# A change to a kernel

A Trainium2 kernel in raw Bass for eight cores. Each change is traced through the code before it is run; then its result is given, and at the end why.

## The inputs

From the reference program:

~~~python
D_MODEL = 1024
BATCH = 16
SEQ = 4096
DEPTH = 1
GRID_W = 64
CTX_LEN = 256
POOL_WIDTH = 512
POOL_WINDOWS = (2, 4, 8, 16)
POOL_GROUPS = len(POOL_WINDOWS)
POOL_GC = POOL_WIDTH // POOL_GROUPS
N_HEADS = 16
N_KV_HEADS = 4
GROUP = N_HEADS // N_KV_HEADS
HEAD_DIM = 64
ATTN_WIDTH = N_HEADS * HEAD_DIM
KV_WIDTH = N_KV_HEADS * HEAD_DIM
WINDOW = 128
Q_BLOCK = 128
ROPE_BASE = 10000.0
ROPE_AXIS_DIM = HEAD_DIM // 2
EPS = 1e-6
NEG_INF = -1e30
SPLITS = (POOL_WIDTH, POOL_WIDTH, ATTN_WIDTH, KV_WIDTH, KV_WIDTH, ATTN_WIDTH, 2 * D_MODEL)
IN_WIDTH = POOL_WIDTH * 2 + ATTN_WIDTH * 2 + KV_WIDTH * 2 + 2 * D_MODEL
K_OFF = 2 * POOL_WIDTH + ATTN_WIDTH
V_OFF = K_OFF + KV_WIDTH
kernel_name = "hybrid_pool_window_gqa_dit_block"
def setup_inputs(seed: int = 0) -> dict:
    key = jax.random.key(seed)
    ks = jax.random.split(key, 16)
    f32 = jnp.float32
    nrm = lambda k, shp, s: jax.random.normal(k, shp, f32) * s
    return {
        "x": nrm(ks[0], (BATCH, SEQ, D_MODEL), 1.0),
        "c": nrm(ks[1], (BATCH, D_MODEL), 1.0),
        "ctx": nrm(ks[2], (BATCH, CTX_LEN, D_MODEL), 1.0),
        "c_ctx": nrm(ks[3], (D_MODEL,), 1.0),
        "w_mod": nrm(ks[4], (DEPTH, D_MODEL, 3 * D_MODEL), 0.5 * D_MODEL ** -0.5),
        "b_mod": nrm(ks[5], (DEPTH, 3 * D_MODEL), 0.02),
        "norm_pre_g": 1.0 + nrm(ks[6], (DEPTH, D_MODEL), 0.05),
        "norm_post_g": 1.0 + nrm(ks[7], (DEPTH, D_MODEL), 0.05),
        "w_in": nrm(ks[8], (DEPTH, D_MODEL, IN_WIDTH), D_MODEL ** -0.5),
        "pool_w": nrm(ks[9], (DEPTH, POOL_GROUPS, POOL_GC, POOL_GC), POOL_GC ** -0.5),
        "pool_scale": 0.5 + nrm(ks[10], (DEPTH, POOL_WIDTH), 0.1),
        "sink": nrm(ks[11], (DEPTH, N_HEADS), 0.5),
        "w_branch_a": nrm(ks[12], (DEPTH, POOL_WIDTH, D_MODEL), POOL_WIDTH ** -0.5),
        "w_branch_b": nrm(ks[13], (DEPTH, ATTN_WIDTH, D_MODEL), ATTN_WIDTH ** -0.5),
        "w_out": nrm(ks[14], (DEPTH, D_MODEL, D_MODEL), D_MODEL ** -0.5),
    }
~~~

## The kernel

This version passes the check below. Parts that the changes do not touch are left out, as marked.

~~~python
import numpy as np
from contextlib import ExitStack
import concourse.bass as bass
import concourse.mybir as mybir
from concourse.ap import AP
from concourse.bass_utils import run_bass_kernel_spmd
F32 = mybir.dt.float32
BF16 = mybir.dt.bfloat16
AF = mybir.ActivationFunctionType
ALU = mybir.AluOpType
D = 1024
NCORES = 8
BPC = 2
CTX = 256
EPS = 1e-6
BIG = 3.0e38
NWB = 11
POOL_WINDOWS = (2, 4, 8, 16)
def rope_tables(L):
    nt = L // 128
    t = np.arange(L)
    freqs = (10000.0 ** (-np.arange(16, dtype=np.float64) / 16.0)).astype(np.float32)
    out = np.zeros((128, 2, L), np.float64)
    for a, pos in enumerate((t // 64, t % 64)):
        ang = (freqs[:, None] * pos.astype(np.float32)[None, :]).astype(np.float32).astype(np.float64)
        for g in range(4):
            out[32 * g + 16 * a:32 * g + 16 * a + 16, 0] = np.cos(ang)
            out[32 * g + 16 * a:32 * g + 16 * a + 16, 1] = np.sin(ang)
    return np.ascontiguousarray(out.reshape(128, 2, nt, 128).transpose(2, 0, 1, 3).reshape(nt, 128, 256).astype(np.float32))
def edge_tables():
    out = np.ones((2, 4, 8), np.float64)
    for g, w in enumerate(POOL_WINDOWS):
        h = w // 2
        for c in range(8):
            if c < h:
                out[0, g, c] = w / (c + h)
            back = 8 - c
            if back < h:
                out[1, g, c] = w / (back + h)
    return np.ascontiguousarray(np.broadcast_to(out.reshape(1, 64), (128, 64)).astype(np.float32))
def mask_tables():
    p = np.arange(128)[:, None]
    q = np.arange(128)[None, :]
    lo = p < 64
    m = np.zeros((128, 256), np.float32)
    m[:, 0:128] = np.where(np.where(lo, p <= q, q <= p), BIG, 0.0)
    m[:, 128:192] = np.where(lo & (q[:, 0:64] <= p), BIG, 0.0)
    m[:, 192:256] = np.where(~lo & (p <= q[:, 64:128]), BIG, 0.0)
    return m
SEMS = """
# ... lines 51 to 53 left out
sc_th trf_cp es_dn ctx_cp foldA_cp mgT_cp
k_mul q_mul msk_dn va_dn gb_dn ga_dn den_dn rec_dn yb_dn gA_dn gB_dn o_gn o_ev o_st n_ss md_dn ya_p ya_dn
sc_dn row_dn fin_dn end_dn wp_dn mdc_dn foldV_cp gt_dn ybT_cp
mh_dn sc0_dn sel_dn id_dn one_dn k_cmb q_cmb pl_op mg_dn n_rs o_rs xe_dn
c_ld bm_ld gp_ld sk_ld ed_ld gr_ld ps_ld pw_ld mk_ld xw_ld
wm0_ld wm1_ld wm2_ld wm3_ld wm4_ld wm5_ld
# ... lines 60 to 63 left out
def build_program(L):
    NT = L // 128
    TT = BPC * NT
    NR, NV, NH, NS = 4, 3, 4, 4
    FRONT = 3
    nc = bass.Bass("TRN2", target_bir_lowering=False, dynamic_dma_scratch_size=2048)
    def din(name, shape):
        return nc.dram_tensor(name, list(shape), F32, kind="ExternalInput").ap()
# ... lines 72 to 89 left out
    y_d = nc.dram_tensor("y", [BPC, L, D], F32, kind="ExternalOutput").ap()
    ggs_d = nc.dram_tensor("gg_scr", [BPC, D], F32, kind="ExternalOutput").ap()
    es = ExitStack()
    def view(t, off, dims):
        a = t[:]
        return AP(a.tensor, a.offset + off, [[a.ap[0][0], 128]] + [list(d) for d in dims])
    def pview(t, p0, pn, off, dims):
        a = t[p0:p0 + pn]
        return AP(a.tensor, a.offset + off, [[a.ap[0][0], pn]] + [list(d) for d in dims])
    def f32_at(t, off, dims):
        a = t[:].bitcast(F32)
        return AP(a.tensor, a.offset + off, [list(a.ap[0])] + [list(d) for d in dims])
    def bf_at(t, off, dims):
        a = t[:].bitcast(BF16)
        return AP(a.tensor, a.offset + off, [list(a.ap[0])] + [list(d) for d in dims])
    with es:
        S = {n: es.enter_context(nc.semaphore(n)) for n in SEMS}
        def sb(name, shape, dt):
            return es.enter_context(nc.sbuf_tensor("s_" + name, list(shape), dt))
        W = sb("W", [128, NWB, 8, 512], BF16)
# ... lines 110 to 122 left out
        vc = [sb(f"vc{i}", [128, 2, 4, 66], BF16) for i in range(2)]
        xs_ = [sb(f"xt{i}", [128, D], F32) for i in range(2)]
        xr = sb("xr", [128, D], F32)
        ropet = sb("ropet", [128, 2, 128], F32)
        xsb = sb("xsb", [128, D], BF16)
        hT = [sb(f"hT{i}", [128, 8, 128], BF16) for i in range(NH)]
        qT = [sb(f"qT{i}", [128, 2, 4, 128], BF16) for i in range(2)]
        scr = [sb(f"scr{i}", [128, 512], F32) for i in range(NS)]
        ub = sb("ub", [128, 512], F32)
        kTo = sb("kTo", [128, 2, 128], BF16)
        kTp = sb("kTp", [128, NV, 2, 128], BF16)
        Vr = [sb(f"Vr{i}", [128, 4, 66], BF16) for i in range(NV)]
        VA = sb("VA", [128, 4, 66], BF16)
        XW = NR * 128 + 16
# ... lines 137 to 143 left out
        PT = sb("PT", [128, 5, 4, 512], BF16)
# ... lines 145 to 147 left out
        ybT = sb("ybT", [128, 8, 128], BF16)
        mg = sb("mg", [128, D], BF16)
        mgT = sb("mgT", [128, 8, 128], BF16)
        small = sb("small", [128, 48], F32)
        pb = [es.enter_context(nc.psum_tensor(f"pb{i}", [128, 512], F32)) for i in range(8)]
        pbT = [t[:].bitcast(BF16) for t in pb]
        sinkb, cT, sc, mT, bmodT, gpreT = [xr[:, a:b] for a, b in ((0, 16), (16, 48), (48, 304), (304, 368), (368, 392), (392, 400))]
        scv = view(xr, 48, [[32, 8], [1, 4]])
        cTv = view(xr, 16, [[4, 8], [1, 4]])
        CT = [hTc, ybT[:]]
        STAGE = [f32_at(PT, 2048, [[1, D]]), f32_at(PT, 3072, [[1, D]]), f32_at(Wa, 0, [[1, D]]), f32_at(Wa, 1024, [[1, D]])]
        WM = [f32_at(wmf[0], 0, [[512, 8], [1, 512]]), f32_at(wmf[1], 0, [[512, 8], [1, 512]]),
              f32_at(W, 7 * 2048, [[512, 8], [1, 512]]), f32_at(W, 9 * 2048, [[512, 8], [1, 512]])]
        WM += WM[:2]
        def rope_at(t, x, n):
            if t in (1, 2):
                return f32_at(mgT, (t - 1) * 256 + x * 128, [[0, n], [1, 128]])
            return f32_at(ropet, x * 128, [[0, n], [1, 128]])
        def xpv(off, g0, ng, n):
            return view(xp, g0 * XW + off, [[XW, ng], [1, n]])
        def khalf(t, h):
            return ((t + 1 - h) % NV) * 256 + 64 * h
        SCB = [[0, 1, 2, 3], [6, 7, 0, 1], [5, 6, 7, 0], [3, 4, 5, 6], [1, 2, 3, 4]]
        BKV, BGM, BA, BO, BXA, BQ, BB, BPV, BGA, BGB = 4, [5, 2, 6, 2], [2, 7], [3, 4], 1, [7, 0], [5, 4], [0, 1, 3, 0], 5, [6, 7]
        BTX, BTY, BTM = 1, 3, 1
        BMOD, BFIN, BTRF, BCTX, BFOLD, BGATE = [0, 1, 4, 7], [2, 5, 0, 2], [3, 6, 1, 5, 0, 3], [3, 4, 2, 5], [6, 7, 0, 1, 2, 3, 4, 5], [0, 1]
        def bxa(t):
            return 2 if t == 1 else 7 if t == 0 else BXA
        def bkv(t):
            return 6 if t == 0 else BKV
        def ba(t, rd):
            return 3 if t == TT - 1 and rd == 0 else BA[rd]
        def bq(t, i):
            return [1, 4][i] if t == 0 else BQ[i]
        OWN, CTX0, NEAR, FAR, CTX1 = range(5)
        def ends(t):
            return t % NT == 0, t % NT == NT - 1
        def pl_cnt(t):
            return 4 * (t + 1) + sum(4 for u in range(t + 1) if u % NT in (0, NT - 1))
        ONES = [t for t in range(1, TT) if any(u >= 0 and u % NT in (0, NT - 1) and (u - 1) % NV == t % NV and u < t <= u + 2 for u in (t - 1, t - 2))]
        ONES = [t for t in ONES if (t - 2) % NT in (0, NT - 1)]
        def one_cnt(t):
            return 5 + sum(1 for u in ONES if u <= t)
        def xe_cnt(t):
            return sum((1 if u % NR == NR - 1 and (u + 1) % NT else 0) + (1 if u % NR == 0 else 0) for u in range(t + 1))
        def pe_program(pe):
            def tok(out, h, blk, c0, n):
                for k in range(8):
                    ins = pe.matmul(out=out, lhsT=h[:, k, :], rhs=W[:, blk, k, c0:c0 + n], start=(k == 0), stop=(k == 7))
                return ins
            def feat(bank, h, blk, nch, first=None):
                for c in range(nch):
                    for k in range(8):
                        if first is not None and c == 0:
                            pe.wait_ge(S["md_dn"], first + k + 1)
                        ins = pe.matmul(out=bank[:, c * 128:(c + 1) * 128], lhsT=W[:, blk, k, c * 128:(c + 1) * 128], rhs=h[:, k, :], start=(k == 0), stop=(k == 7))
                return ins
            def turn(out, src, ks=range(8)):
                for k in ks:
                    ins = pe.transpose(out=out[:, k * 128:(k + 1) * 128], in_=src[:, k * 128:(k + 1) * 128], identity=ident[:])
                return ins
            def mod_mm(blk):
                bank = pb[BMOD[blk] if blk < 4 else BGATE[blk - 4]]
                for k in range(8):
                    for j in range(4):
                        ins = pe.matmul(out=bank[32 * j:32 * j + 32, 0:128], lhsT=sc[:, k * 32:(k + 1) * 32], rhs=WM[blk][:, k, j * 128:(j + 1) * 128],
                                        start=(k == 0), stop=(k == 7))
                return ins
            def fin(blk):
                pe.wait_ge(S["row_dn"], blk + 1)
                pe.matmul(out=pb[BFIN[blk]][:, blk * 16:(blk + 1) * 16], lhsT=scr[blk % 2][:, 0:128], rhs=view(sel, 0, [[1, 16]]),
                          start=True, stop=True).then_inc(S["fin_mm"], 1)
            def turn_front(i, n):
                pe.wait_ge(S["n_sc"], n + 1)
                turn(pbT[BTRF[i]], xsb).then_inc(S["trf_mm"], 1)
            def ctx_kv(i, j):
                pe.wait_ge(S["mdc_dn"], 8 * (i + 1))
                h = CT[j]
                bank = pb[BCTX[i]]
                feat(bank, h, 0, 2)
                tok(bank[:, 256:512], h, 0, 256, 256).then_inc(S["ctx_mm"], 1)
            def kv(t):
                h = hT[t % NH]
                if t > 1:
                    pe.wait_ge(S["md_dn"], 8 * (t + 1))
                bank = pb[bkv(t)]
                feat(bank, h, 0, 2, first=8 * t if t < 2 else None)
                tok(bank[:, 256:512], h, 0, 256, 256).then_inc(S["kv_mm"], 1)
            def xa(t):
                feat(pb[bxa(t)], hT[t % NH], 1, 4).then_inc(S["xa_mm"], 1)
            def q(t, i):
                feat(pb[bq(t, i)], hT[t % NH], 2 + i, 4).then_inc(S["q_mm"], 1)
            def gb(t, i):
                tok(pb[BGB[i]][:], hT[t % NH], 4 + i, 0, 512).then_inc(S["gb_mm"], 1)
            def ga(t):
                feat(pb[BGA], hT[t % NH], 6, 4).then_inc(S["ga_mm"], 1)
            def gm(t, i):
                tok(pb[BGM[i]][:], hT[t % NH], 7 + i, 0, 512).then_inc(S["gm_mm"], 1)
            def A(t, rd):
                if rd == 0:
                    pe.wait_ge(S["ya_dn"], t + 1)
                for k in range(4):
                    ins = pe.matmul(out=pb[ba(t, rd)][:], lhsT=ya[:, k * 128:(k + 1) * 128], rhs=Wa[:, k, rd * 512:(rd + 1) * 512], start=(k == 0), stop=(k == 3))
                ins.then_inc(S["A_mm"], 1)
            def B(t, rd):
                if rd == 0 and t < FRONT:
                    pe.wait_ge(S["ybT_cp"], t + 1)
                elif rd == 0:
                    pe.wait_ge(S["ybT_tr"], 16 * (t - FRONT + 1))
                for k in range(8):
                    ins = pe.matmul(out=pb[BB[rd]][:], lhsT=ybT[:, k, :], rhs=Wb[:, k, rd * 512:(rd + 1) * 512], start=(k == 0), stop=(k == 7))
                ins.then_inc(S["B_mm"], 1)
            def out(t, nb, bank, src):
                for k in range(8):
                    ins = pe.matmul(out=pb[bank][:], lhsT=src[:, k, :], rhs=Wo[:, k, nb * 512:(nb + 1) * 512], start=(k == 0), stop=(k == 7))
                ins.then_inc(S["o_mm"], 1)
            def scores(p, v):
# ... lines 265 to 268 left out
                for x in range(2):
                    for g in range(4):
                        bank = pb[SCB[v][g]]
                        halves = None
                        if v == FAR:
                            halves = [(khalf((prev, nxt)[h], h), 64 * h, [[128, 4], [1, 64]], 256) for h in range(2)]
                        elif v == NEAR and (first or last):
                            halves = [(khalf((nxt, prev)[h], h), 0, [[1, 512]], 512) for h in range(2)]
                        if halves:
# ... lines 278 to 280 left out
                        else:
                            if v == OWN:
                                lk = pview(kTo, 32 * g, 32, x * 128, [[1, 128]])
                            elif v == NEAR:
                                lk = pview(kTp, 32 * g, 32, khalf(nxt, 0) + x * 128, [[1, 128]])
                            else:
# ... lines 287 to 290 left out
            def pv(p, g):
                b = (p // NT) % 2
                pe.wait_ge(S["ex_dn"], 20 * p + 16 + g + 1)
                bank = pb[BPV[g]]
                vals = [pview(Vr[p % NV], 0, 128, g * 66, [[1, 65]]), pview(vc[b], 0, 128, g * 66, [[1, 65]]), pview(VA, 0, 128, g * 66, [[1, 65]]),
                        pview(Vr[(p - 1) % NV], 0, 128, g * 66, [[1, 65]]), pview(vc[b], 0, 128, (4 + g) * 66, [[1, 65]])]
                for r in range(4):
                    for v in range(5):
                        ins = pe.matmul(out=bank[:, r * 128:r * 128 + 65], lhsT=PT[:, v, g, r * 128:(r + 1) * 128], rhs=vals[v], start=(v == 0), stop=(v == 4))
                ins.then_inc(S["pv_mm"], 1)
# ... lines 301 to 327 left out
            for k in range(8):
                if k == 0:
                    pe.wait_ge(S["trf_cp"], 2)
                elif k == 1:
                    pe.wait_ge(S["row_dn"], 4)
                elif k == 2:
                    pe.wait_ge(S["fin_dn"], 3)
                elif k == 3:
                    pe.wait_ge(S["trf_cp"], 3)
                elif k == 4:
                    pe.wait_ge(S["fin_dn"], 4)
                elif k == 5:
                    pe.wait_ge(S["ctx_cp"], 2)
                elif k == 6:
                    pe.wait_ge(S["ctx_cp"], 4)
                else:
                    pe.wait_ge(S["trf_cp"], 4)
                for g in range(4):
                    ins = pe.matmul(out=pb[BFOLD[k]][:, g * 128:(g + 1) * 128], lhsT=view(PT, g * 1024 + k * 128, [[1, 128]]), rhs=mg[:, g * 128:(g + 1) * 128],
                                    start=True, stop=True)
                ins.then_inc(S["fold_mm"], 1)
# ... lines 349 to 374 left out
            for p in range(TT):
# ... lines 376 to 380 left out
                else:
# ... lines 382 to 388 left out
                    if p <= 2 and p + 1 < TT:
                        pe.wait_ge(S["md_dn"], 8 * (p + 2))
                pe.wait_ge(S["q_cmb"], 2 * (p + 1))
                pe.wait_ge(S["k_cmb"], 4 * (p + 1))
                scores(p, OWN)
                if P:
                    if p == 0:
                        pe.wait_ge(S["q_mul"], 4)
                    elif p >= 2:
                        pe.wait_ge(S["gB_dn"], 2 * (p - 1))
                    kv(p + 1)
# ... lines 400 to 439 left out
                if G:
                    pe.wait_ge(S["gA_dn"], 2 * (p - 1) + 1)
                    if p == 1:
                        pe.wait_ge(S["w8_ld"], 16)
                    gm(p - 1, 1)
                if O:
                    pe.wait_ge(S["o_gn"], 2 * (p - 2) + 2)
                elif P:
                    pe.wait_ge(S["v_cp"], p + 2)
                    pe.wait_ge(S["k_mul"], p + 2)
# ... lines 450 to 505 left out
                if p in (1, 2):
                    if p == 1:
                        pe.wait_ge(S["md_dn"], 8 * 4)
                    pe.wait_ge(S["mg_dn"], 2 * p)
                    turn(pbT[BTM], mg).then_inc(S["tmg_mm"], 1)
                if P:
                    if G:
                        pe.wait_ge(S["gA_dn"], 2 * (p - 1) + 2)
                    gb(p + 1, 1)
            t = TT - 1
# ... lines 516 to 519 left out
            pe.wait_ge(S["yb_dn"], 4 * TT)
            pe.wait_ge(S["gA_dn"], 2 * t)
            A(t, 0)
            pe.wait_ge(S["gB_dn"], 2 * t)
# ... lines 524 to 529 left out
            B(t, 1)
            pe.wait_ge(S["mg_dn"], 2 * t + 1)
            turn(pbT[0], mg, range(4)).then_inc(S["tmg_mm"], 1)
            pe.wait_ge(S["mgT_tr"], 16 * (t - 1 - FRONT + 2))
            out(t - 1, 0, 3, mgT)
            out(t - 1, 1, 1, mgT)
            pe.wait_ge(S["mg_dn"], 2 * t + 2)
            pe.wait_ge(S["mgT_cp"], 3)
            turn(pbT[0], mg, range(4, 8)).then_inc(S["tmg_mm"], 1)
            pe.wait_ge(S["mgT_cp"], 4)
            out(t, 0, 5, hT[TT % NH])
            out(t, 1, 6, hT[TT % NH])
        def act_program(act):
            def n_sq(n, src):
                act.activation(out=xsb[:], in_=src, func=AF.Square, accum_out=small[:, 0:1]).then_inc(S["n_sq"], 1)
            def n_sc(n, src):
                act.wait_ge(S["n_rs"], n + 1)
                act.activation(out=xsb[:], in_=src, func=AF.Copy, scale=small[:, 2:3]).then_inc(S["n_sc"], 1)
            def turn_front(i, dst):
                act.wait_ge(S["trf_mm"], i + 1)
                act.activation(out=AP(dst.tensor, dst.offset, [list(dst.ap[0]), [1, D]]), in_=pbT[BTRF[i]], func=AF.Copy).then_inc(S["trf_cp"], 1)
            def ctx_kv(i, b, j):
                act.wait_ge(S["ctx_mm"], i + 1)
                act.activation(out=vc[b][:, j, :, 0:64], in_=view(pb[BCTX[i]], 256, [[64, 4], [1, 64]]), func=AF.Copy).then_inc(S["ctx_cp"], 1)
                act.activation(out=kTc[b][:, :, j * 128:(j + 1) * 128], in_=view(pb[BCTX[i]], 0, [[128, 2], [1, 128]]), func=AF.Copy).then_inc(S["ctx_cp"], 1)
            def v(t):
                act.wait_ge(S["kv_mm"], t + 1)
                act.activation(out=Vr[t % NV][:, :, 0:64], in_=view(pb[bkv(t)], 256, [[64, 4], [1, 64]]), func=AF.Copy).then_inc(S["v_cp"], 1)
            def xa(t):
                act.wait_ge(S["xa_mm"], t + 1)
                if t >= 4:
                    act.wait_ge(S["pl_op"], pl_cnt(t - 3))
                act.activation(out=xpv(8 + (t % NR) * 128, 0, 4, 128), in_=view(pb[bxa(t)], 0, [[128, 4], [1, 128]]), func=AF.Copy).then_inc(S["xp_cp"], 1)
            def ex(p, v):
                for g in range(4):
                    act.wait_ge(S["sc_mm"], 20 * p + 4 * v + g + 1)
                    bank = pb[SCB[v][g]]
                    if v == FAR:
                        act.activation(out=view(PT, (v * 4 + g) * 512, [[128, 4], [1, 64]]), in_=view(bank, 0, [[64, 4], [1, 64]]), func=AF.Exp, scale=0.125).then_inc(S["ex_dn"], 1)
                    else:
                        act.activation(out=PT[:, v, g, :], in_=bank[:], func=AF.Exp, scale=0.125).then_inc(S["ex_dn"], 1)
            def tanh(dst, bank):
                return act.activation(out=dst, in_=pb[bank][:], func=AF.Tanh, scale=0.5)
            def gb(t, i):
                act.wait_ge(S["gb_mm"], 2 * t + i + 1)
                if i == 1:
                    act.wait_ge(S["gb_dn"], 2 * t + 1)
                elif t >= 1:
                    act.wait_ge(S["ga_dn"], t)
                tanh(ttmp[:], BGB[i]).then_inc(S["gb_th"], 1)
            def gm(t, i):
                act.wait_ge(S["gm_mm"], 4 * t + i + 1)
                if i >= 2:
                    act.wait_ge(S["gA_dn"] if i == 2 else S["gB_dn"], 2 * t + 1)
                elif t >= 1:
                    act.wait_ge(S["gA_dn"] if i == 0 else S["gB_dn"], 2 * t)
                tanh(Tm[i % 2][:], BGM[i]).then_inc(S["gm_th"], 1)
            def o_sq(t, nb, bank):
                act.wait_ge(S["o_mm"], 2 * t + nb + 1)
                if nb == 0:
                    act.wait_ge(S["gb_dn"], 2 * min(t + 2, TT - 1) + 2)
                    if t >= 1:
                        act.wait_ge(S["o_st"], t)
                act.wait_ge(S["o_sq"], 2 * t + nb) if t or nb else None
                act.activation(out=ttmp[:], in_=pb[bank][:], func=AF.Square, accum_out=small[:, 3 + nb:4 + nb]).then_inc(S["o_sq"], 1)
            act.wait_ge(S["c_ld"], 16)
            act.wait_ge(S["sc0_dn"], 1)
            act.activation(out=scv, in_=cTv, func=AF.Tanh, scale=0.5).then_inc(S["sc_th"], 1)
            act.wait_ge(S["x0_ld"], 16)
            n_sq(0, xs_[0][:])
            n_sc(0, xs_[0][:])
            turn_front(0, hTc)
            act.wait_ge(S["x1_ld"], 16)
            n_sq(1, xs_[1][:])
            n_sc(1, xs_[1][:])
            turn_front(1, ybT[:])
            act.wait_ge(S["st0_ld"], 16)
# ... lines 607 to 635 left out
            for p in range(TT):
# ... lines 637 to 656 left out
                if N2:
                    t = p + 2
                    act.wait_ge(S["x0_ld"] if t % 2 == 0 else S["x1_ld"], 16 * (t // 2 + 1))
                    if t - 1 > FRONT:
                        act.wait_ge(S["hT_tr"], 16 * (t - 1 - FRONT))
                    elif t > 2:
                        act.wait_ge(S["trx_mm"], t - 2)
                    else:
                        act.wait_ge(S["trf_mm"], 6)
                    n_sq(t + 4, xs_[t % 2][:])
                ex(p, CTX1)
                if N2:
                    n_sc(p + 6, xs_[p % 2][:])
                if G:
                    gm(p - 1, 2)
# ... lines 672 to 704 left out
        def dve_program(dve):
            def n_ss(n):
                dve.wait_ge(S["n_sq"], n + 1)
                dve.tensor_scalar_add(out=small[:, 1:2], in0=small[:, 0:1], scalar1=float(D * EPS)).then_inc(S["n_ss"], 1)
            def row(blk):
                dve.wait_ge(S["mod_mm"], blk + 1)
                if blk >= 2:
                    dve.wait_ge(S["fin_mm"], blk - 1)
                dve.tensor_copy(out=scr[blk % 2][:, 0:128], in_=pb[BMOD[blk]][:, 0:128]).then_inc(S["row_dn"], 1)
            def fin(blk):
                dve.wait_ge(S["fin_mm"], blk + 1)
                if blk == 0:
                    dve.wait_ge(S["bm_ld"], 16)
                dve.tensor_tensor(out=view(xr, 304 + blk * 16, [[4, 4], [1, 4]]), in0=view(pb[BFIN[blk]], blk * 16, [[4, 4], [1, 4]]),
                                  in1=view(xr, 368 + blk * 4, [[1, 4], [0, 4]]), op=ALU.add).then_inc(S["fin_dn"], 1)
            def modulate(dst, src, j, sem, ks=range(8)):
                for k in ks:
                    dve.tensor_scalar(out=dst[:, k, :], in0=src(k), scalar1=gs[:, k * 4 + j:k * 4 + j + 1], scalar2=sh[:, k * 4 + j:k * 4 + j + 1],
                                      op0=ALU.mult, op1=ALU.add).then_inc(S[sem], 1)
            def mod_ctx(i, j):
                h = CT[j]
                dve.wait_ge(S["trf_cp"], [1, 2, 5, 6][i])
                modulate(h, lambda k: h[:, k, :], 2, "mdc_dn")
            def kmul(t):
                s = scr[1]
                dve.wait_ge(S["v_cp"], t + 1)
                if t in (1, 2):
                    dve.wait_ge(S["rope1_ld"] if t == 1 else S["rope2_ld"], 16)
                else:
                    dve.wait_ge(S["rope_ld"], 16 * max(1, t - 1))
                if t >= 1:
                    dve.wait_ge(S["q_cmb"], 2 * t)
                bank = pb[bkv(t)]
                dve.tensor_tensor(out=view(s, 0, [[128, 2], [1, 128]]), in0=view(bank, 0, [[128, 2], [1, 128]]), in1=rope_at(t, 0, 2), op=ALU.mult)
                dve.tensor_tensor(out=view(s, 256, [[128, 2], [1, 128]]), in0=view(bank, 128, [[-128, 2], [1, 128]]), in1=rope_at(t, 1, 2), op=ALU.mult).then_inc(S["k_mul"], 1)
            def qmul(t, bank, s, x):
                dve.tensor_tensor(out=view(s, 0, [[128, 4], [1, 128]]), in0=view(pb[bank], 0, [[128, 4], [1, 128]]), in1=rope_at(t, x, 4), op=ALU.mult).then_inc(S["q_mul"], 1)
            def q0(t):
                dve.wait_ge(S["q_mm"], 2 * t + 1)
                if t >= 3:
                    dve.wait_ge(S["mg_dn"], 2 * (t - 2))
                qmul(t, bq(t, 0), scr[0], 0)
                dve.wait_ge(S["k_cmb"], 4 * (t + 1))
                qmul(t, bq(t, 0), scr[1], 1)
            def q1(t):
                dve.wait_ge(S["q_mm"], 2 * t + 2)
                if t >= 3:
                    dve.wait_ge(S["o_ev"], 2 * (t - 2))
                qmul(t, bq(t, 1), scr[2], 1)
                qmul(t, bq(t, 1), scr[3], 0)
            def V_edges(p):
                first, last = ends(p)
                o = (p - 1) % NV
                prev, nxt = Vr[o], Vr[(p + 1) % NV]
                if p >= 1:
                    dve.wait_ge(S["pv_mm"], 4 * p)
                dve.wait_ge(S["one_dn"], one_cnt(min(p + 1, TT - 1)))
                dve.wait_ge(S["v_cp"], min(p + 2, TT))
                def part(t, h):
                    return pview(t, 64 * h, 64, 0, [[1, 264]])
                if first:
                    dve.memset(part(VA, 1), 0.0).then_inc(S["va_dn"], 1)
                else:
                    dve.tensor_copy(out=part(VA, 1), in_=part(prev, 1)).then_inc(S["va_dn"], 1)
                if last:
                    dve.memset(part(VA, 0), 0.0)
                else:
                    dve.tensor_copy(out=part(VA, 0), in_=part(nxt, 0))
                if first:
                    dve.memset(part(prev, 0), 0.0)
                dve.wait_ge(S["va_dn"], 2 * p + 1)
                if last:
                    dve.memset(part(prev, 1), 0.0).then_inc(S["va_dn"], 1)
                else:
                    dve.tensor_copy(out=part(prev, 1), in_=part(nxt, 1)).then_inc(S["va_dn"], 1)
            def mask(v, hh, co, ci, cm, n):
                o = (v * 4 + 2 * hh) * 512
                dve.tensor_tensor(out=view(PT, o + co, [[128, 8], [1, n]]), in0=view(PT, o + ci, [[128, 8], [1, n]]),
                                  in1=view(maskb, cm, [[0, 8], [1, n]]), op=ALU.min).then_inc(S["msk_dn"], 1)
            def gate(tm, bank, dst):
                return dve.scalar_tensor_tensor(out=dst[:], in0=Tm[tm][:], scalar=1.0, in1=pb[bank][:], op0=ALU.add, op1=ALU.mult)
            def gA(t, rd):
                dve.wait_ge(S["A_mm"], 2 * t + rd + 1)
                dve.wait_ge(S["gm_th"], 4 * t + 2 * rd + 1)
                if t or rd:
                    dve.wait_ge(S["mg_dn"], 2 * t + rd)
                gate(0, ba(t, rd), ub).then_inc(S["gA_dn"], 1)
            def gB(t, rd):
                dve.wait_ge(S["B_mm"], 2 * t + rd + 1)
                dve.wait_ge(S["gm_th"], 4 * t + 2 * rd + 2)
                if rd == 0:
                    dve.wait_ge(S["q_cmb"], 2 * min(t + 3, TT))
                gate(1, BB[rd], scr[0] if rd == 0 else scr[2]).then_inc(S["gB_dn"], 1)
            def gain(t, nb, bank, s):
                dve.wait_ge(S["o_sq"], 2 * t + nb + 1)
                if t % NT == 0 and nb == 0:
                    dve.wait_ge(S["gg_ld"], 16 * (t // NT + 1))
                if t < TT - 1 and nb == 0:
                    dve.wait_ge(S["q_cmb"], 2 * min(t + 3, TT))
                if t >= 1 and nb == 0:
                    dve.wait_ge(S["mg_dn"], 2 * t)
                dve.tensor_tensor(out=s[:], in0=pb[bank][:], in1=gg[:, nb * 512:(nb + 1) * 512], op=ALU.mult).then_inc(S["o_gn"], 1)
            def o_st(t):
                dve.wait_ge(S["o_sq"], 2 * t + 2)
                dve.scalar_tensor_tensor(out=small[:, 5:6], in0=small[:, 3:4], scalar=float(D * 16.0 * EPS), in1=small[:, 4:5], op0=ALU.add, op1=ALU.add).then_inc(S["o_st"], 1)
            def o_ev(t, nb, s, dst):
                dve.scalar_tensor_tensor(out=dst[:, nb * 512:(nb + 1) * 512], in0=s[:], scalar=small[:, 6:7], in1=dst[:, nb * 512:(nb + 1) * 512],
                                         op0=ALU.mult, op1=ALU.add).then_inc(S["o_ev"], 1)
            def pv(p, g):
                dve.wait_ge(S["pv_mm"], 4 * p + g + 1)
                ob = pb[BPV[g]]
                dn, rc = 8 + 4 * g, 24 + 4 * g
                dve.tensor_tensor(out=small[:, dn:dn + 4], in0=view(ob, 64, [[128, 4]]), in1=esink[:, 4 * g:4 * g + 4], op=ALU.add).then_inc(S["den_dn"], 1)
                dve.wait_ge(S["den_dn"], 4 * p + g + 1)
                dve.reciprocal(out=small[:, rc:rc + 4], in_=small[:, dn:dn + 4]).then_inc(S["rec_dn"], 1)
                dve.wait_ge(S["rec_dn"], 4 * p + g + 1)
                for r in range(4):
                    co = (4 * g + r) * 64
                    ins = dve.scalar_tensor_tensor(out=yb[:, co:co + 64], in0=ob[:, r * 128:r * 128 + 64], scalar=small[:, rc + r:rc + r + 1], in1=Gb[:, co:co + 64],
                                                   op0=ALU.mult, op1=ALU.mult)
                ins.then_inc(S["yb_dn"], 1)
            def silu(dst, bank):
                return dve.scalar_tensor_tensor(out=dst, in0=ttmp[:], scalar=1.0, in1=pb[bank][:], op0=ALU.add, op1=ALU.mult)
            def gb(t, i):
                dve.wait_ge(S["gb_th"], 2 * t + i + 1)
                if t >= 1:
                    dve.wait_ge(S["yb_dn"], 4 * (t - 1) + 2 * (i + 1))
                silu(Gb[:, i * 512:(i + 1) * 512], BGB[i]).then_inc(S["gb_dn"], 1)
            def gate_row(h):
                o, s = sA[:, h, 0:128], S["gt_dn"]
                dve.wait_ge(S["gate_mm"], h + 1)
                if h == 0:
                    dve.wait_ge(S["gr_ld"], 16)
                dve.tensor_tensor(out=o, in0=pb[BGATE[h]][:, 0:128], in1=ub[:, h * 128:(h + 1) * 128], op=ALU.add).then_inc(s, 1)
                dve.wait_ge(S["gt_dn"], 2 * h + 1)
                dve.scalar_tensor_tensor(out=o, in0=o, scalar=32.0, in1=ub[:, 256 + h * 128:384 + h * 128], op0=ALU.mult, op1=ALU.mult).then_inc(s, 1)
            dve.wait_ge(S["sc_th"], 1)
            dve.scalar_tensor_tensor(out=scv, in0=scv, scalar=1.0, in1=cTv, op0=ALU.add, op1=ALU.mult).then_inc(S["sc_dn"], 1)
            dve.wait_ge(S["sc_dn"], 1)
            dve.tensor_scalar_mul(out=scv, in0=scv, scalar1=0.5).then_inc(S["sc_dn"], 1)
            row(0)
            n_ss(0)
            fin(0)
            row(1)
            n_ss(1)
            fin(1)
            row(2)
            n_ss(2)
            fin(2)
            row(3)
            n_ss(3)
            fin(3)
            dve.wait_ge(S["fin_dn"], 4)
            dve.wait_ge(S["gp_ld"], 16)
            dve.tensor_copy(out=sh[:], in_=mT[:, 0:32])
            dve.scalar_tensor_tensor(out=view(gs, 0, [[4, 8], [1, 4]]), in0=view(xr, 304 + 32, [[4, 8], [1, 4]]), scalar=1.0,
                                     in1=view(xr, 392, [[1, 8], [0, 4]]), op0=ALU.add, op1=ALU.mult).then_inc(S["end_dn"], 1)
            dve.wait_ge(S["end_dn"], 1)
            dve.tensor_scalar_mul(out=gs[:], in0=gs[:], scalar1=32.0).then_inc(S["end_dn"], 1)
            dve.wait_ge(S["ps_ld"], 16)
            dve.wait_ge(S["pw_ld"], 16)
            for g in range(4):
                ins = dve.scalar_tensor_tensor(out=mg[:, g * 128:(g + 1) * 128], in0=scr[3][:, g * 128:(g + 1) * 128], scalar=-1.0 / POOL_WINDOWS[g],
                                               in1=scr[2][:, g * 128:(g + 1) * 128], op0=ALU.mult, op1=ALU.mult)
            ins.then_inc(S["wp_dn"], 1)
            dve.wait_ge(S["end_dn"], 2)
            mod_ctx(0, 0)
# ... lines 872 to 890 left out
            for p in range(TT):
# ... lines 892 to 897 left out
                if O:
                    gain(p - 2, 0, BO[0], scr[2])
                    gain(p - 2, 1, BO[1], scr[3])
                    o_st(p - 2)
                for hh in range(2):
# ... lines 903 to 905 left out
                    mask(NEAR, hh, 0, 0, 0, 128)
                if O:
                    dve.wait_ge(S["o_rs"], p - 1)
                    dve.wait_ge(S["xr_ld"], 16 * (p - 1))
                    o_ev(p - 2, 0, scr[2], xr)
                    o_ev(p - 2, 1, scr[3], xr)
                for hh in range(2):
                    dve.wait_ge(S["ex_dn"], 20 * p + 14 + 2 * hh)
                    mask(FAR, hh, 64, 0, 192, 64)
                    dve.wait_ge(S["msk_dn"], 6 * p + 3 + 2 * hh)
                    mask(FAR, hh, 0, 0, 128, 64)
                if P:
                    q0(p + 1)
                if N2:
                    n_ss(p + 6)
                if P:
                    q1(p + 1)
                if G:
                    gB(p - 1, 0)
                    gA(p - 1, 1)
                if p == 0:
                    dve.wait_ge(S["es_dn"], 1)
                elif p > FRONT:
                    dve.wait_ge(S["ybT_tr"], 16 * (p - FRONT))
                else:
                    dve.wait_ge(S["tyb_mm"], p)
                dve.wait_ge(S["gb_dn"], 2 * p + 2)
                for g in range(4):
                    pv(p, g)
                if G and p > 1:
                    gB(p - 1, 1)
                j = (p + 2) // NT
                if N2 and p + 2 > FRONT:
                    h = hT[(p + 2) % NH]
                    src = lambda k: h[:, k, :]
                    dve.wait_ge(S["hT_tr"], 16 * (p + 2 - FRONT))
                elif N2:
                    h = hT[(p + 2) % NH]
                    src = lambda k: pbT[BTX][:, k * 128:(k + 1) * 128]
                    dve.wait_ge(S["trx_mm"], p + 1)
                if N2:
                    modulate(h, src, j, "md_dn", range(4))
                dve.wait_ge(S["ga_th"], p + 1)
                if G:
                    dve.wait_ge(S["ya_dn"], p)
                silu(Ga[:], BGA).then_inc(S["ga_dn"], 1)
                if N2:
                    modulate(h, src, j, "md_dn", range(4, 6))
                if P:
                    gb(p + 1, 0)
                if p == 1:
                    gB(0, 1)
                if p < FRONT:
                    dve.wait_ge(S["tyb_mm"], p + 1)
                    dve.tensor_copy(out=view(ybT, 0, [[1, 1024]]), in_=pbT[BTY]).then_inc(S["ybT_cp"], 1)
                if N2:
                    modulate(h, src, j, "md_dn", range(6, 8))
                if P:
                    gb(p + 1, 1)
                dve.wait_ge(S["pl_op"], pl_cnt(p))
                if G:
                    dve.wait_ge(S["A_mm"], 2 * p)
                sums = [view(sA, 7, [[1, 128]]), view(sB, 6, [[1, 128]]), view(sA, 2 * 142 + 4, [[1, 128]]), view(sB, 2 * 140, [[1, 128]])]
                for g in range(4):
                    ins = dve.scalar_tensor_tensor(out=ya[:, g * 128:(g + 1) * 128], in0=xpv(8 + (p % NR) * 128, g, 1, 128), scalar=float(POOL_WINDOWS[g]), in1=sums[g],
                                                   op0=ALU.mult, op1=ALU.subtract)
                ins.then_inc(S["ya_p"], 1)
                dve.wait_ge(S["ya_p"], p + 1)
                dve.wait_ge(S["ga_dn"], p + 1)
                dve.tensor_tensor(out=ya[:], in0=ya[:], in1=Ga[:], op=ALU.mult).then_inc(S["ya_dn"], 1)
            t = TT - 1
            gA(t, 0)
            gB(t, 0)
            gA(t, 1)
            gB(t, 1)
            gain(t - 1, 0, 3, scr[3])
            gain(t - 1, 1, 1, scr[1])
            o_st(t - 1)
            dve.wait_ge(S["mg_dn"], 2 * TT)
            gain(t, 0, 5, scr[2])
            dve.wait_ge(S["o_rs"], t)
            dve.wait_ge(S["xr_ld"], 16 * t)
            o_ev(t - 1, 0, scr[3], xr)
            o_ev(t - 1, 1, scr[1], xr)
            o_st(t)
            gain(t, 1, 6, scr[0])
            dve.wait_ge(S["o_rs"], TT)
            dve.wait_ge(S["o_gn"], 2 * TT)
            o_ev(t, 0, scr[2], xs_[t % 2])
            o_ev(t, 1, scr[0], xs_[t % 2])
        def pool_program(pool):
            def cast(dst, src, sem):
                pool.dma_start(out=dst, in_=src).then_inc(S[sem], 16)
            def load_w(blk):
                cast(view(W, blk * 4096, [[1, 4096]]), win_d[blk], f"w{blk}_ld")
            def n_rs(n):
                pool.wait_ge(S["n_ss"], n + 1)
                pool.tensor_tensor(out=small[:, 2:3], in0=small[:, 1:2], in1=mh[:], op=ALU.pow).then_inc(S["n_rs"], 1)
            def o_rs(t):
                pool.wait_ge(S["o_st"], t + 1)
                pool.tensor_tensor(out=small[:, 6:7], in0=small[:, 5:6], in1=mh[:], op=ALU.pow).then_inc(S["o_rs"], 1)
            def kcomb(t):
                s = scr[1]
                if t in ONES:
                    pool.wait_ge(S["pv_mm"], 4 * (t - 1))
                    pool.memset(Vr[t % NV][:, :, 64:66], 1.0).then_inc(S["one_dn"], 1)
                pool.wait_ge(S["k_mul"], t + 1)
                o0, o1 = khalf(t, 0), khalf(t, 1)
                if t >= 2:
                    pool.wait_ge(S["sc_mm"], 20 * (t - 1))
                for x in range(2):
                    pool.tensor_tensor(out=view(kTp, o0 + x * 128, [[o1 - o0, 2], [1, 64]]), in0=view(s, x * 128, [[64, 2], [1, 64]]),
                                       in1=view(s, 256 + x * 128, [[64, 2], [1, 64]]), op=(ALU.subtract if x == 0 else ALU.add)).then_inc(S["k_cmb"], 1)
                if t >= 1:
                    pool.wait_ge(S["sc_mm"], 20 * (t - 1) + 4)
                for x in range(2):
                    pool.tensor_tensor(out=kTo[:, x, :], in0=s[:, x * 128:(x + 1) * 128], in1=s[:, 256 + x * 128:384 + x * 128],
                                       op=(ALU.subtract if x == 0 else ALU.add)).then_inc(S["k_cmb"], 1)
            def qcomb(t):
                qq = qT[t % 2]
                if t >= 2:
                    pool.wait_ge(S["sc_mm"], 20 * (t - 1))
                pool.wait_ge(S["q_mul"], 4 * t + 3)
                pool.tensor_tensor(out=view(qq, 0, [[1, 512]]), in0=scr[0][:], in1=scr[2][:], op=ALU.subtract).then_inc(S["q_cmb"], 1)
                pool.wait_ge(S["q_mul"], 4 * t + 4)
                pool.tensor_tensor(out=view(qq, 512, [[1, 512]]), in0=scr[1][:], in1=scr[3][:], op=ALU.add).then_inc(S["q_cmb"], 1)
            def xedge(t):
                r = t % NR
                if r == NR - 1 and (t + 1) % NT:
                    pool.wait_ge(S["xp_cp"], t + 1)
                    if t >= 4:
                        pool.wait_ge(S["pl_op"], pl_cnt(t - 3))
                    pool.tensor_copy(out=xpv(0, 0, 4, 8), in_=xpv(NR * 128, 0, 4, 8)).then_inc(S["xe_dn"], 1)
                if r == 0:
                    if t >= 4:
                        pool.wait_ge(S["pl_op"], pl_cnt(t - 2))
                    if t % NT:
                        pool.wait_ge(S["xp_cp"], t + 1)
                        pool.tensor_copy(out=xpv(8 + NR * 128, 0, 4, 8), in_=xpv(8, 0, 4, 8)).then_inc(S["xe_dn"], 1)
                    else:
                        pool.memset(xpv(0, 0, 4, 8), 0.0).then_inc(S["xe_dn"], 1)
            def merge(t, rd):
                pool.wait_ge(S["gB_dn"], 2 * t + rd + 1)
                if rd == 0 and t >= FRONT:
                    pool.wait_ge(S["mgT_tr"], 16 * (t - 1 - FRONT + 2))
                elif rd == 0 and t >= 1:
                    pool.wait_ge(S["tmg_mm"], t)
                pool.tensor_tensor(out=mg[:, rd * 512:(rd + 1) * 512], in0=ub[:], in1=(scr[0] if rd == 0 else scr[2])[:], op=ALU.add).then_inc(S["mg_dn"], 1)
            def sums(p):
                first, last = ends(p)
                r = p % NR
                o = 8 + r * 128
                n = pl_cnt(p - 1) if p else 0
                if last:
                    pool.memset(xpv(8 + NR * 128, 0, 4, 8), 0.0).then_inc(S["xe_dn"], 1)
                pool.wait_ge(S["xp_cp"], min(p + 2, TT))
                pool.wait_ge(S["xe_dn"], xe_dn_at(p))
                if p == 0:
                    pool.wait_ge(S["ggs_st"], 128)
                else:
                    pool.wait_ge(S["ya_p"], p)
                def av(g0, ng, off, w):
                    return view(sA, g0 * 142 + off, [[142, ng], [1, w]])
                def bv(g0, ng, off, w):
                    return view(sB, (g0 - 1) * 140 + off, [[140, ng], [1, w]])
                pool.tensor_tensor(out=av(0, 4, 0, 142), in0=xpv(o - 8, 0, 4, 142), in1=xpv(o - 7, 0, 4, 142), op=ALU.add).then_inc(S["pl_op"], 1)
                pool.wait_ge(S["pl_op"], n + 1)
                pool.tensor_tensor(out=bv(1, 3, 0, 140), in0=av(1, 3, 0, 140), in1=av(1, 3, 2, 140), op=ALU.add).then_inc(S["pl_op"], 1)
                pool.wait_ge(S["pl_op"], n + 2)
                pool.tensor_tensor(out=av(2, 2, 0, 136), in0=bv(2, 2, 0, 136), in1=bv(2, 2, 4, 136), op=ALU.add).then_inc(S["pl_op"], 1)
                pool.wait_ge(S["pl_op"], n + 3)
                pool.tensor_tensor(out=bv(3, 1, 0, 128), in0=av(3, 1, 0, 128), in1=av(3, 1, 8, 128), op=ALU.add).then_inc(S["pl_op"], 1)
                if first or last:
                    c0 = 0 if first else 120
                    ends_at = [av(0, 1, 7 + c0, 8), bv(1, 1, 6 + c0, 8), av(2, 1, 4 + c0, 8), bv(3, 1, c0, 8)]
                    pool.wait_ge(S["pl_op"], n + 4)
                    if p == 0:
                        pool.wait_ge(S["ed_ld"], 16)
                    for g in range(4):
                        pool.tensor_tensor(out=ends_at[g], in0=ends_at[g], in1=view(edge, ((0 if first else 1) * 4 + g) * 8, [[8, 1], [1, 8]]), op=ALU.mult).then_inc(S["pl_op"], 1)
            def xe_dn_at(p):
                return xe_cnt(min(p + 1, TT - 1)) + sum(1 for u in range(p + 1) if u % NT == NT - 1)
            pool.memset(mh[:], -0.5).then_inc(S["mh_dn"], 1)
            pool.memset(sc, 0.0).then_inc(S["sc0_dn"], 1)
            pool.memset(sel[:], 0.0).then_inc(S["mh_dn"], 1)
            pool.wait_ge(S["mh_dn"], 2)
            pool.affine_select(out=sel[:], in_=sel[:], pattern=[[-32, 4], [-1, 4]], compare_op=ALU.not_equal, fill=1.0, base=0, channel_multiplier=1).then_inc(S["sel_dn"], 1)
            pool.memset(ident[:], 0.0).then_inc(S["mh_dn"], 1)
            pool.wait_ge(S["mh_dn"], 3)
            pool.affine_select(out=ident[:], in_=ident[:], pattern=[[-1, 128]], compare_op=ALU.not_equal, fill=1.0, base=0, channel_multiplier=1).then_inc(S["id_dn"], 1)
            for j in range(NV):
                pool.memset(Vr[j][:, :, 64:66], 1.0).then_inc(S["one_dn"], 1)
            for j in range(BPC):
                pool.memset(vc[j][:, :, :, 64:66], 1.0).then_inc(S["one_dn"], 1)
            pool.wait_ge(S["wm2_ld"], 16)
            load_w(0)
            cast(view(PT, 0, [[1, 4096]]), wxa_d, "xw_ld")
            load_w(2)
            load_w(3)
            for n in range(4):
                n_rs(n)
            pool.wait_ge(S["mod_mm"], 1)
            pool.dma_start(out=view(wmf[0], 0, [[1, 4096]]), in_=wmod_d[4]).then_inc(S["wm4_ld"], 16)
            pool.wait_ge(S["mod_mm"], 2)
            pool.dma_start(out=view(wmf[1], 0, [[1, 4096]]), in_=wmod_d[5]).then_inc(S["wm5_ld"], 16)
            load_w(4)
            load_w(5)
            load_w(6)
            cast(view(maskb, 0, [[1, 256]]), mask_d, "mk_ld")
            kcomb(0)
            n_rs(4)
            xedge(0)
            n_rs(5)
            qcomb(0)
            pool.wait_ge(S["mod_mm"], 3)
            load_w(7)
            pool.wait_ge(S["n_sc"], 6)
            cast(view(Wa, 0, [[1, 4096]]), wa_d, "wa_ld")
            load_w(8)
            pool.wait_ge(S["gate_mm"], 1)
            cast(bf_at(wmf[0], 0, [[1, 8192]]), wb_d, "wb_ld")
            pool.wait_ge(S["mod_mm"], 4)
            load_w(9)
# ... lines 1129 to 1152 left out
        def sp_program(sp):
            def ld(dst, src, sem):
                sp.dma_start(out=dst, in_=src).then_inc(S[sem], 16)
            def x_at(t):
                return x_d[t // NT, (t % NT) * 128:(t % NT + 1) * 128, :]
            def load_x(t):
                ld(xs_[t % 2][:], x_at(t), "x0_ld" if t % 2 == 0 else "x1_ld")
            ld(cT, cT_d, "c_ld")
            ld(view(wmf[0], 0, [[1, 4096]]), wmod_d[0], "wm0_ld")
# ... lines 1162 to 1164 left out
            for j in range(2):
                ld(xs_[j][:], ctx_d[0, j * 128:(j + 1) * 128, :], f"x{j}_ld")
            ld(f32_at(W, 9 * 2048, [[1, 4096]]), wmod_d[3], "wm3_ld")
            ld(gpreT, gpreT_d, "gp_ld")
            for i in range(2):
                ld(STAGE[i], x_at(i), f"st{i}_ld")
            ld(scr[2][:], pscale_d.partition_broadcast(128), "ps_ld")
            ld(scr[3][:], poolw_d, "pw_ld")
            ld(f32_at(ropet, 0, [[1, 256]]), rope_d[0], "rope_ld")
            for t in (1, 2):
                ld(f32_at(mgT, (t - 1) * 256, [[1, 256]]), rope_d[t % NT], f"rope{t}_ld")
            ld(sinkb, sink_d.partition_broadcast(128), "sk_ld")
            ld(view(edge, 0, [[1, 64]]), edge_d, "ed_ld")
            ld(ub[:], grow_d, "gr_ld")
            sp.wait_ge(S["w0_ld"], 16)
            for j in range(2):
# ... lines 1181 to 1189 left out
            for p in range(TT):
# ... lines 1191 to 1194 left out
                if O:
                    if p >= 3:
                        sp.wait_ge(S["y_st"], 16 * (p - 2))
                    ld(xr[:], x_at(p - 2), "xr_ld")
                if O and (p - 1) % NT == 0:
                    sp.wait_ge(S["o_gn"], 2 * (p - 1))
                    ld(gg[:], ggs_d[1:2, :].partition_broadcast(128), "gg_ld")
                if O:
                    sp.wait_ge(S["o_ev"], 2 * (p - 1))
                    ld(y_d[(p - 2) // NT, ((p - 2) % NT) * 128:((p - 2) % NT + 1) * 128, :], xr[:], "y_st")
                if 1 <= p and N2:
                    sp.wait_ge(S["q_mul"], 4 * (p + 2))
# ... lines 1207 to 1214 left out
                if p >= FRONT:
                    sp.wait_ge(S["yb_dn"], 4 * (p + 1))
                    sp.wait_ge(S["B_mm"], 2 * p)
                    sp.dma_start(out=ybT[:], in_=yb[:], transpose=True).then_inc(S["ybT_tr"], 16)
                    sp.wait_ge(S["mg_dn"], 2 * p)
                    sp.wait_ge(S["o_mm"], 2 * (p - 1))
                    sp.dma_start(out=mgT[:], in_=mg[:], transpose=True).then_inc(S["mgT_tr"], 16)
            t = TT - 1
            sp.wait_ge(S["y_st"], 16 * (t - 1))
            ld(xr[:], x_at(t - 1), "xr_ld")
            sp.wait_ge(S["o_ev"], 2 * t)
            ld(y_d[(t - 1) // NT, ((t - 1) % NT) * 128:((t - 1) % NT + 1) * 128, :], xr[:], "y_st")
            for nb in range(2):
                sp.wait_ge(S["o_ev"], 2 * t + nb + 1)
                ld(y_d[t // NT, (t % NT) * 128:(t % NT + 1) * 128, nb * 512:(nb + 1) * 512], xs_[t % 2][:, nb * 512:(nb + 1) * 512], "yl_st")
            sp.wait_ge(S["y_st"], 16 * t)
            sp.wait_ge(S["yl_st"], 32)
# ... lines 1232 to 1241 left out
    def split_halves(a, nr):
        a = a.reshape(D, 4, nr, 2, 2, 16)
        return a.transpose(0, 4, 2, 1, 3, 5).reshape(D, -1)
# ... lines 1245 to 1254 left out
    def blocks(a):
        n = a.shape[1] // 512
        return f(a.reshape(8, 128, n, 512).transpose(2, 1, 0, 3).reshape(n, 128, 4096))
    def rows(a):
        return f(a.reshape(-1, 128, a.shape[1]).transpose(1, 0, 2).reshape(128, -1))
    def gate_rows(b, g):
        return f(np.concatenate([np.repeat(v.reshape(2, 4, 1, 128)[h], 32, axis=1).reshape(128, 128) for v in (b, g) for h in range(2)], axis=1))
# ... lines 1262 to 1280 left out
_PROGRAMS = {}
# ... lines 1282 to 1292 left out
    for core in range(NCORES):
# ... lines 1294 to 1309 left out
def kernel(**inputs):
    return kernel_impl(**inputs)
~~~

## The check

Each version is built for the chip and then run in the instruction-level simulator with its race detector on. The run must end, and the outputs must be finite and agree with the reference within bounds. A version can fail by a data race, a semaphore race, a deadlock, NaN or inf, wrong values, a read of memory that it has not written, or a refusal by the build. The simulator fills memory that was never written with NaN and refuses most reads of bytes that still belong to an earlier tile. The race detector takes semaphore waits and drains, with what follows from them, as order. Queue order serves between TensorE's matmuls and transposes, except in the row-tile case below; on another engine it does not order a compute instruction's write after an earlier compute instruction's read, whatever the distance. It also counts as data races, when nothing orders them, two engines on one PSUM bank and 32-partition quadrant, reads included; two matmuls from different row tiles of one tiling mode into one bank and quadrant; and two Pool instructions in which different Q7 cores both read or both write the same 16 partitions, the cores being counted from each operand's start partition. A wait on an engine's compute instruction covers its earlier compute instructions. Most reads of SBUF or PSUM bytes last written under another tensor's name are refused, padding included.

## Change 1, to the kernel above

~~~diff
--- before.py
+++ after.py
@@ -786,14 +786,16 @@
             def gA(t, rd):
                 dve.wait_ge(S["A_mm"], 2 * t + rd + 1)
                 dve.wait_ge(S["gm_th"], 4 * t + 2 * rd + 1)
-                if t or rd:
-                    dve.wait_ge(S["mg_dn"], 2 * t + rd)
-                gate(0, ba(t, rd), ub).then_inc(S["gA_dn"], 1)
+                if rd:
+                    dve.wait_ge(S["q_cmb"], 2 * min(t + 3, TT))
+                elif t:
+                    dve.wait_ge(S["mg_dn"], 2 * t)
+                gate(0, ba(t, rd), scr[3] if rd else ub).then_inc(S["gA_dn"], 1)
             def gB(t, rd):
                 dve.wait_ge(S["B_mm"], 2 * t + rd + 1)
                 dve.wait_ge(S["gm_th"], 4 * t + 2 * rd + 2)
                 if rd == 0:
-                    dve.wait_ge(S["q_cmb"], 2 * min(t + 3, TT))
+                    dve.wait_ge(S["q_cmb"], min(2 * t + 5, 2 * TT))
                 gate(1, BB[rd], scr[0] if rd == 0 else scr[2]).then_inc(S["gB_dn"], 1)
             def gain(t, nb, bank, s):
                 dve.wait_ge(S["o_sq"], 2 * t + nb + 1)
@@ -978,21 +980,22 @@
             gB(t, 0)
             gA(t, 1)
             gB(t, 1)
-            gain(t - 1, 0, 3, scr[3])
-            gain(t - 1, 1, 1, scr[1])
+            gain(t - 1, 0, 3, scr[1])
+            dve.wait_ge(S["mg_dn"], 2 * t + 1)
+            gain(t - 1, 1, 1, scr[0])
             o_st(t - 1)
             dve.wait_ge(S["mg_dn"], 2 * TT)
             gain(t, 0, 5, scr[2])
             dve.wait_ge(S["o_rs"], t)
             dve.wait_ge(S["xr_ld"], 16 * t)
-            o_ev(t - 1, 0, scr[3], xr)
-            o_ev(t - 1, 1, scr[1], xr)
+            o_ev(t - 1, 0, scr[1], xr)
+            o_ev(t - 1, 1, scr[0], xr)
             o_st(t)
-            gain(t, 1, 6, scr[0])
+            gain(t, 1, 6, scr[3])
             dve.wait_ge(S["o_rs"], TT)
             dve.wait_ge(S["o_gn"], 2 * TT)
             o_ev(t, 0, scr[2], xs_[t % 2])
-            o_ev(t, 1, scr[0], xs_[t % 2])
+            o_ev(t, 1, scr[3], xs_[t % 2])
         def pool_program(pool):
             def cast(dst, src, sem):
                 pool.dma_start(out=dst, in_=src).then_inc(S[sem], 16)
@@ -1050,7 +1053,7 @@
                     pool.wait_ge(S["mgT_tr"], 16 * (t - 1 - FRONT + 2))
                 elif rd == 0 and t >= 1:
                     pool.wait_ge(S["tmg_mm"], t)
-                pool.tensor_tensor(out=mg[:, rd * 512:(rd + 1) * 512], in0=ub[:], in1=(scr[0] if rd == 0 else scr[2])[:], op=ALU.add).then_inc(S["mg_dn"], 1)
+                pool.tensor_tensor(out=mg[:, rd * 512:(rd + 1) * 512], in0=(scr[3] if rd else ub)[:], in1=(scr[2] if rd else scr[0])[:], op=ALU.add).then_inc(S["mg_dn"], 1)
             def sums(p):
                 first, last = ends(p)
                 r = p % NR
~~~

### Trace

1. The hunks, in order.
 - `gA`: round 1 now writes scr[3] instead of ub, and its wait moves from mg_dn 2t+1 to q_cmb 2·min(t+3,TT). Round 0 keeps ub and mg_dn 2t for t ≥ 1.
 - `gB`: the round 0 wait on q_cmb becomes min(2t+5, 2TT).
 - DVE tail: gain(t-1) goes to scr[1] and scr[0] (was scr[3], scr[1]), with a new wait mg_dn 2t+1 before the second. gain(t,1) goes to scr[3] (was scr[0]), and the o_ev calls follow.
 - `merge`: round 1 reads scr[3]+scr[2]; round 0 still reads ub+scr[0].

2. Operand legality. `gate(0, ba(t, rd), scr[3] ...)` has one PSUM input (bank 7, or 3 in the last round 0), one SBUF input Tm[0] and an F32 [128,512] output. scr[3] has the same shape and dtype as ub. `merge` on Pool reads two SBUF tiles from partition 0, so the cores keep to their own partitions and PSUM is not touched.

3. Does merge(t,1) see the gA write? It waits `gB_dn, 2 * t + rd + 1` = 2t+2, raised by gB(t,1). On DVE the loop has gA(p-1,1) right after gB(p-1,0), and gB(p-1,1) later (after the pv calls, or after gb(p+1,0) at p=1). A wait on an engine's compute instruction covers its earlier compute instructions, so both scr[3] and scr[2] have landed.

4. scr[3] in a middle trip, p=5. DVE order: gain(3,1) writes it, o_ev(3,1) reads it, q1(6) writes it, gA(4,1) writes it. Pool's qcomb(6) reads it between the last two: `in0=scr[1][:], in1=scr[3][:]`, which brings q_cmb to 14. gA(4,1) waits 2·min(7,TT) = 14, exactly that read. That read itself waited for q_mul 28, so the write by q1(6) is behind it too. The write/read pair is closed.

5. Can the wait of 14 block for ever? q1(6) is issued on DVE before gA(4,1), so q_mul 28 needs nothing later from DVE. On Pool, qcomb(6) must come before merge(4,0). The loop order on Pool is in left-out lines, but the old gB(4,0) already waited for 14 and merge(4,0) waits for that gB, so the old pairing could finish only with qcomb(6) ahead. The change leaves Pool's order alone, and no new edge points backwards.

6. scr[3] across trips: merge(4,1) reads it during p=5, and the next writer is gain(4,1) at p=6. Is the read ordered first? gain(4,0), just ahead on DVE, waits o_sq 9; ACT's o_sq(4,0) waits o_mm 9; out(4,0) takes mgT, which SP transposes from mg after `mg_dn, 2 * p` = 10, the count merge(4,1) reaches. The PE wait inside the loop is left out, though the tail shows its form, `mgT_tr, 16 * (t - 1 - FRONT + 2)`. The printed gain(4,0) writes scr[2], another operand of that same merge(4,1), so the chain that protects scr[2] reaches scr[3] through one instruction. q0(7) then waits mg_dn 10 explicitly before q1(7) writes scr[3].

7. First trips. At p=0 there is no gA. At p=1, q1(2) writes scr[3] with no merge before it; gA(0,1) waits q_cmb 6, qcomb(2) complete. At p=2, gain(0,1) has no mg_dn wait of its own, but o_sq(0) follows out(0), whose input comes from `turn(pbT[BTM], mg)` at p=1 after mg_dn 2. q0(3) waits mg_dn 2 as well. Nothing is open in these trips.

8. Last loop trip, p=TT-1: P is false, so no q1 precedes gA(TT-2,1), and q_cmb 2TT may be met long before. Then o_ev(TT-3,1) reads scr[3] and gA(TT-2,1) overwrites it on the same engine. DVE queue order does not order that write after the read. Is there a wait between? After o_ev come the FAR masks: `mask(FAR, hh, 64, ...)` then `wait_ge(S["msk_dn"], 6 * p + 3 + 2 * hh)`. With two NEAR increments per trip, 6p+3 is the increment of the first FAR mask, issued after both o_ev. That wait covers o_ev, so gA starts behind a completed read. The write by gain(TT-3,1) is covered likewise.

9. The weaker gB wait. gB(t,0) writes scr[0]. The qcomb(t+2) read of scr[0] is its first instruction, `in0=scr[0][:], in1=scr[2][:]`, giving q_cmb 2(t+2)+1 = 2t+5. For t=0 that is 5, for t=4 it is 13, and at t=TT-2 and TT-1 it caps at 2TT. Pool alone raises q_cmb, in queue order, with FIFO queues on GpSimdE, so the odd value has one meeting increment. scr[2] is read by the same instruction, so gB(t,1) is safe too.

10. What the removed mg_dn 2t+1 wait served. ub: gA(t,1) no longer writes it; the next writer gA(t+1,0) waits mg_dn 2t+2. scr[0]: the next writer q0(t+3), in trips that have one, waits mg_dn 2(t+1). gA_dn 2t+2 may now rise sooner; its printed PE user in the loop reuses bank 7 in gb(p+1,1), which needs only gA's read finished.

11. Tail, t=TT-1. gA(t,0) waits mg_dn 2t, so merge(t-1,1) has finished with scr[3] and scr[2], and merge(t-1,0) with scr[0]. gB(t,0) may write scr[0]; gA(t,1) may write scr[3]; gB(t,1) may write scr[2].

12. gain(t-1,0) writes scr[1]: it waits q_cmb 2TT, after the last qcomb read; kcomb reads are earlier on Pool. gain(t-1,1) writes scr[0], which merge(t,0) reads: the new `dve.wait_ge(S["mg_dn"], 2 * t + 1)` is that merge. Can it hang? merge(t,0) needs gB(t,0), already issued, and mgT_tr for t-1, which SP raises after mg_dn 2t and earlier out calls. None of these needs gain(t-1,1).

13. Bank 3: out(t-1,0) overwrites what gA(t,0) reads. PE waits mg_dn 2t+1 first, and merge(t,0) follows gB(t,0), issued after gA(t,0). Closed.

14. The end. o_ev(t-1) reads scr[1] and scr[0] after `o_rs, t`, which follows o_st(t-1), issued behind both gains. gain(t,0) to scr[2] and gain(t,1) to scr[3] come after mg_dn 2TT, so merge(t,1) has read both. o_ev(t,1) reads scr[3] after `o_gn, 2 * TT`. All pairs match their new tiles.

15. Weighing: no fault was found. The riskiest new access is the scr[3] write by gA(TT-2,1) after o_ev(TT-3,1), closed by the msk_dn 6p+3 wait; next is the scr[3] read by merge across trips, closed through mg_dn and out. The remaining doubt is the hidden Pool and PE loop lines. The forecast is that the version passes.

Verdict before the run: it passes the check (chance of passing: 92 in 100).

### Result

The version passed the check. It also gave the right result on a Trainium2 chip.

## Why change 1 passed

A near version failed with a data race:

~~~text
RaceCondition: Single-core race (core 0)
WRITE(s_scr3) without proper synchronization with prior op READ(s_scr3) which is Pool instruction #981, but this WRITE is only synchronized with Pool instructions through #980.
Prior Instruction I-16737 :  PL TensorTensor out=[dt.bfloat16@s_mg_set+512:[[1024, 128], [1, 512]]] in=[dt.float32@s_scr3_set:[[512, 128], [1, 512]], dt.float32@s_scr2_set:[[512, 128], [1, 512]]] op=AluOpType.add  update:S[mg_dn]++1
Current Instruction I-14576 : DVE TensorTensor out=[dt.float32@s_scr3_set:[[512, 128], [1, 512]]] in=[dt.float32@pb3_set:[[512, 128], [1, 512]], dt.float32@s_gg_set:[[1024, 128], [1, 512]]] op=AluOpType.mult  update:S[o_gn]++1
~~~

From that version to this one:

~~~diff
--- before.py
+++ after.py
@@ -981,6 +981,7 @@
             gA(t, 1)
             gB(t, 1)
-            gain(t - 1, 0, 3, scr[3])
-            gain(t - 1, 1, 1, scr[1])
+            gain(t - 1, 0, 3, scr[1])
+            dve.wait_ge(S["mg_dn"], 2 * t + 1)
+            gain(t - 1, 1, 1, scr[0])
             o_st(t - 1)
             dve.wait_ge(S["mg_dn"], 2 * TT)
@@ -988,12 +989,12 @@
             dve.wait_ge(S["o_rs"], t)
             dve.wait_ge(S["xr_ld"], 16 * t)
-            o_ev(t - 1, 0, scr[3], xr)
-            o_ev(t - 1, 1, scr[1], xr)
+            o_ev(t - 1, 0, scr[1], xr)
+            o_ev(t - 1, 1, scr[0], xr)
             o_st(t)
-            gain(t, 1, 6, scr[0])
+            gain(t, 1, 6, scr[3])
             dve.wait_ge(S["o_rs"], TT)
             dve.wait_ge(S["o_gn"], 2 * TT)
             o_ev(t, 0, scr[2], xs_[t % 2])
-            o_ev(t, 1, scr[0], xs_[t % 2])
+            o_ev(t, 1, scr[3], xs_[t % 2])
         def pool_program(pool):
             def cast(dst, src, sem):
~~~

The near version broke in the tail. After the change `merge(t,1)` reads scr[3] on Pool, while the near version still wrote scr[3] with `gain(t - 1, 0, 3, scr[3])` directly after `gB(t, 1)`. The message names that pair: the DVE write takes pb3 and increments o_gn, and the Pool read takes scr[3] and scr[2]. In the loop pb3 goes to scr[2], so only the tail gain fits.

That gain waits for o_sq, hence for `out(t - 1, 0, 3, mgT)`, which PE issues after mg_dn 2t+1. Pool was therefore known to be finished only through `merge(t,0)`, likely Pool #980; `merge(t,1)`, #981, raises 2t+2. The message's rule decides: the write must be synchronized with that read.

The passing version puts this gain in scr[1], which no merge reads and whose last qcomb read is behind q_cmb 2TT. The second gain goes to scr[0], behind `dve.wait_ge(S["mg_dn"], 2 * t + 1)`. scr[3] is rewritten only by `gain(t, 1, 6, scr[3])`, after `dve.wait_ge(S["mg_dn"], 2 * TT)`. In the original kernel the old destination was safe because `merge(t,1)` read ub and scr[2]. The near version on a chip: not run.

The trace in hindsight. Steps 11, 12 and 14 decided it: they give every tail write to a scr buffer its last Pool reader, and the near version fails exactly there. Step 15 ranked the write by gA(TT-2,1) as riskiest instead. That place is sound too: the two NEAR masks come before both o_ev calls, so msk_dn 6p+3 is the first FAR mask. Recounted and correct: q_cmb 14 and q_mul 28 in step 4, mg_dn 10 in step 6, 5 and 13 in step 9. One slip: step 2 gives the PSUM input as bank 7, or 3 in the last round 0, but `BA` is `[2, 7]`, so every other round 0 reads bank 2; the legality it argues is unaffected. Steps 5 and 6 met left-out Pool and PE loop lines and argued from printed waits. The result settles these doubts for the checker, and the chip run gave the right result.

To carry over. When a merge starts reading a scratch buffer that tail code also writes, find for each tail write the last read on the other engine and compare its exact semaphore count with what the write's waits reach: here 2t+1 against the needed 2t+2.
